# A change to a kernel

A Trainium2 kernel in raw Bass. Each change is traced through the code before it is run; then its result is given, and at the end why.

## The inputs

From the reference program:

~~~python
D_MODEL = 2048
BATCH = 1
SEQ = 256
DEPTH = 1
EPS = 1e-6
CHUNK = 128
A_GROUPS = 8
A_WIDTH = 1024
A_GROUP_DIM = A_WIDTH // A_GROUPS
B_WIDTH = 1024
SHORT_CONV = 3
ATTN_HEADS = 8
ATTN_HEAD_DIM = 128
C_WIDTH = ATTN_HEADS * ATTN_HEAD_DIM
IDX_HEADS = 16
IDX_HEAD_DIM = 64
TOPK_MAX = 256
Q_BLOCK = 128
NUM_BUCKETS = 32
MAX_DISTANCE = 128
NEG_INF = -1e30
SECTION_SIZES = (
    A_WIDTH, A_WIDTH, A_WIDTH,
    B_WIDTH, B_WIDTH, B_WIDTH, B_WIDTH,
    C_WIDTH, C_WIDTH, C_WIDTH, C_WIDTH,
    IDX_HEADS * IDX_HEAD_DIM, IDX_HEAD_DIM, IDX_HEADS,
    D_MODEL, D_MODEL, D_MODEL,
)
IN_COLS = 18512
kernel_name = "hybrid_gated_sgu_shortconv_dsa"
_drawn_inputs = setup_inputs
def setup_inputs(seed: int = 0) -> dict:
    key = jax.random.key(seed)
    ks = jax.random.split(key, 14)
    f32 = jnp.float32
    nrm = lambda k, shape, s: jax.random.normal(k, shape, f32) * s
    return {
        "x": nrm(ks[0], (BATCH, SEQ, D_MODEL), 1.0),
        "norm_g": 1.0 + nrm(ks[1], (DEPTH, D_MODEL), 0.02),
        "w_in": nrm(ks[2], (DEPTH, D_MODEL, IN_COLS), D_MODEL ** -0.5),
        "a_ws": nrm(ks[3], (DEPTH, A_GROUPS, CHUNK, CHUNK), CHUNK ** -0.5),
        "a_b": 1.0 + nrm(ks[4], (DEPTH, A_GROUPS, CHUNK), 0.1),
        "b_conv": nrm(ks[5], (DEPTH, SHORT_CONV, B_WIDTH), SHORT_CONV ** -0.5),
        "p_a": nrm(ks[6], (DEPTH, A_WIDTH, D_MODEL), A_WIDTH ** -0.5),
        "p_b": nrm(ks[7], (DEPTH, B_WIDTH, D_MODEL), B_WIDTH ** -0.5),
        "p_c": nrm(ks[8], (DEPTH, C_WIDTH, D_MODEL), C_WIDTH ** -0.5),
        "w_o": nrm(ks[9], (DEPTH, D_MODEL, D_MODEL), D_MODEL ** -0.5),
        "rel_bias": nrm(ks[10], (NUM_BUCKETS, ATTN_HEADS), 0.5),
        "final_g": 1.0 + nrm(ks[11], (D_MODEL,), 0.02),
    }
def setup_inputs(seed=0):
    import zlib
    import numpy as np
    out = dict(_drawn_inputs(seed))
    spreads = {}
    factors = {'norm_g': 3.01, 'final_g': 8.444, 'a_b': 5.079, 'rel_bias': 4.338}
    for name, (base, spread) in spreads.items():
        noise = np.random.default_rng([zlib.crc32(name.encode()), seed]).standard_normal(out[name].shape)
        drawn = base * np.exp(spread * noise) if base else spread * noise
        out[name] = __import__('jax').numpy.asarray(drawn.astype(out[name].dtype))
    for name, factor in factors.items():
        out[name] = (out[name] * factor).astype(out[name].dtype)
    return out
~~~

## The kernel

This version passes the check below. Parts that the changes do not touch are left out, as marked.

~~~python
from contextlib import ExitStack
import concourse.bass as bass
from concourse import mybir
F32 = mybir.dt.float32
F32R = mybir.dt.float32r
ACT = mybir.ActivationFunctionType
ALU = mybir.AluOpType
AX_X = mybir.AxisListType.X
P = 128
SEQ = 256
D = 2048
T = SEQ // P
KD = D // P
WIDTH = 1024
KW = WIDTH // P
HEADS = 8
IDX_HEADS = 16
IDX_DIM = 64
TOPK = 64
BUCKETS = 32
MAX_DISTANCE = 128
TAPS = 3
EPS = 1e-6
NEG = -1e30
TAKEN = -3e38
SCALE = float(P) ** -0.5
N = 512
RING = 4
KS = 2
SUB = KD // KS
SUBP = KW // KS
A_U, A_V, A_Z = 0, 1024, 2048
B_G, B_C, B_X, B_Z = 3072, 4096, 5120, 6144
C_Q, C_K, C_V, C_Z = 7168, 8192, 9216, 10240
I_Q, I_K = 11264, 12288
G_A, G_B, G_C = 12368, 14416, 16464
IKW = IDX_DIM + IDX_HEADS
PHASE1 = [(C_Z, 2), (I_Q, 2)]
PHASE2 = [(C_Q, 6), (B_G, 2)]
# ... lines 40 to 52 left out
SUBO = SUBP0 + 4 * 3 * SUBP
SUBS = SUBO + 4 * SUB
CH1, CH2, CH3, CH4, CH5, CH6, CH7, CHP, CHO = 1, 5, 13, 15, 19, 27, 35, 37, 49
Q, K, V, BG, BX, BZ = 0, 2, 4, 6, 8, 10
EARLY = 12
CZ, IQ, BC, AZ, YB, AU, AV, GB, GC, GA = 0, 2, 2, 2, 2, 4, 6, 6, 10, 14
KEEP = 18
def trunk(nc, x, norm_g, w_in, a_ws, a_b, b_conv, p_a, p_b, p_c, w_o, rel_bias, final_g,
          identity, flip, buckets, out):
    table_dram = nc.dram_tensor("bias_table", (HEADS, N), F32).ap()
# ... lines 63 to 67 left out
    with ExitStack() as ctx:
        def sb(name, shape, dt=F32):
            return ctx.enter_context(nc.sbuf_tensor(name, shape, dt))
        def sem(name):
            return ctx.enter_context(nc.semaphore(name))
# ... lines 73 to 75 left out
        hh = sb("hh", [P, KD, SEQ], F32R)
        hl = sb("hl", [P, KD, SEQ], F32R)
        guard = nc.sbuf_tensor("early", [P, T, EARLY * N], F32)
        early = guard.__enter__()
# ... lines 80 to 82 left out
        keep = sb("keep", [P, T, KEEP * N])
        ws_t = sb("ws_t", [P, KW, P])
        ident = sb("ident", [P, P])
# ... lines 86 to 89 left out
        stats = sb("stats", [P, 48])
        psum = ctx.enter_context(nc.psum_tensor("psum", [P, 8, N], F32))
        acc = [psum[:, t] for t in range(T)]
        bank = [psum[:, 2 + i] for i in range(6)]
        acc_p = [[psum[:, T * b + t] for t in range(T)] for b in range(3)]
        bank_m = [psum[:, 6 + i] for i in range(2)]
        def section(buf, slot, n=2):
            return buf[:, :, slot * N:(slot + n) * N]
        def chunk(buf, slot, t):
            return buf[:, t, bass.ds(slot * N, N)]
        def block(buf, slot, i):
            return buf[:, :, bass.ds(slot * N + i * P, P)]
        def blk(ap):
            return ap.rearrange("p (a c) -> p a c", c=P)
        x_s = section(keep, 4, 4)
        squared = section(keep, 0, 4)
        xg = section(keep, 12, 4)
        g_row = early[0:1, 1, 0:D]
        ones = early[0:1, 1, 2048:2048 + P]
        g_all = [psum[:, i] for i in (7, 6, 1, 0)]
        g_s = keep[:, 0, 8 * N:12 * N]
        diag = early[:, 1, 2560:2560 + T * P].rearrange("p (t c) -> p t c", t=T)
        ikw_acc = psum[0:IKW, 7, 0:SEQ]
        ws_s = early[:, 0, 0:KW * P]
        small = early[:, 0, 2048:2048 + P]
        onehot = early[0:BUCKETS, 0, 2560:2560 + N]
        rel = early[0:BUCKETS, 0, 3072:3072 + HEADS]
        table = early[0:HEADS, 0, 3584:3584 + N]
        flip_s = early[:, 0, 4096:4096 + P]
        iw_s = early[IDX_DIM:IKW, 0, 4608:4608 + SEQ]
        bias_rev = keep[:, 1, 8 * N:12 * N]
        bias = keep[:, 0, 8 * N:12 * N].rearrange("p (h s) -> p h s", h=HEADS)
        bias_m = keep[:, 0, 12 * N:18 * N].rearrange("p (h s) -> p h s", h=HEADS)
        score = keep[:, 0, 4 * N:4 * N + 384]
# ... lines 124 to 132 left out
        prob_t = keep[:, 1, 16 * N:16 * N + 384]
        nmax, rowsum, rrow = stats[:, 16:18], stats[:, 18:20], stats[:, 20:22]
        cg_s = early[:, 0, 0:N].rearrange("p (w t c) -> p w t c", w=2, t=T)
        conv_y = early[:, 0, N:N + SEQ]
        wsg = early[:, 0, 2 * N:2 * N + P]
        merged = section(keep, 0, 1)
        part = section(keep, 1, 1)
        x_o = section(keep, 2, 4)
        fg_all = keep[:, 0, 10 * N:14 * N]
        y_out = section(keep, 14, 4)
        ssq = stats[:, 24:32].rearrange("p (t c) -> p t c", t=T)
        var, root, inv, tmp2 = stats[:, 32:34], stats[:, 34:36], stats[:, 36:38], stats[:, 38:40]
        scratch = stats[:, 40:41]
        x_loaded = [sem(f"x_loaded{i}") for i in range(2 * T)]
        g_loaded = sem("g_loaded")
        ident_loaded, small_loaded = sem("ident_loaded"), sem("small_loaded")
        raw_loaded = [sem(f"raw_loaded{s}") for s in range(RING)]
        high_split = sem("high_split")
        low_split = sem("low_split")
        sub_used = sem("sub_used")
        tile0_done = sem("tile0_done")
        evac = [sem(f"evac{t}") for t in range(T)]
        sq_done, var_done, root_done = sem("sq_done"), sem("var_done"), sem("root_done")
        norm_step = sem("norm_step")
        const_ready, g_ready, g_copied, diag_ready = sem("const_ready"), sem("g_ready"), sem("g_copied"), sem("diag_ready")
        xt_done, hh_ready, hl_ready = sem("xt_done"), sem("hh_ready"), sem("hl_ready")
        xg_ready = [sem(f"xg_ready{t}") for t in range(T)]
        iws_ready, iwt_done, iw_ready = sem("iws_ready"), sem("iwt_done"), sem("iw_ready")
        small_done, small_ready, ws_masked = sem("small_done"), sem("small_ready"), sem("ws_masked")
        table_done, table_ready, table_stored = sem("table_done"), sem("table_ready"), sem("table_stored")
        bias_loaded, bias_done, bias_ready = sem("bias_loaded"), sem("bias_done"), sem("bias_ready")
        iq_ready, iqt_done, iqt_ready = sem("iq_ready"), sem("iqt_done"), sem("iqt_ready")
        index_done, relu_ready, score_step = sem("index_done"), sem("relu_ready"), sem("score_step")
        score_masked, top_step, mask_ready, bias_masked = sem("score_masked"), sem("top_step"), sem("mask_ready"), sem("bias_masked")
        silu_ready, gate_step = sem("silu_ready"), sem("gate_step")
        qk_ready, qkt_done, qkt_ready, logit_done = sem("qk_ready"), sem("qkt_done"), sem("qkt_ready"), sem("logit_done")
        soft_step, prob_ready, probt_done, probt_ready = sem("soft_step"), sem("prob_ready"), sem("probt_done"), sem("probt_ready")
        pv_done, yc_step = sem("pv_done"), sem("yc_step")
        cg_ready, cgt_done, conv_step = sem("cg_ready"), sem("cgt_done"), sem("conv_step")
# ... lines 172 to 181 left out
        def _(sp):
            for i in range(2 * T):
                t, half = i // 2, slice((i % 2) * WIDTH, (i % 2 + 1) * WIDTH)
                sp.dma_start(x_s[:, t, half], x_v[:, t, half]).then_inc(x_loaded[i], 16)
            for n in range(2):
                sp.dma_start(raw[:, n, 0:KW * IKW].rearrange("p (k c) -> p k c", k=KW),
                             w_in_v[:, n * KW:(n + 1) * KW, I_K:I_K + IKW]).then_inc(raw_loaded[n], 16)
            def load(n, slot, k0, weights, col):
                sp.wait_ge(low_split, n - RING + 1)
                sp.dma_start(raw[:, slot].rearrange("p (k c) -> p k c", k=KS),
                             weights[:, k0:k0 + KS, bass.ds(col, N)]).then_inc(raw_loaded[slot], 16)
# ... lines 193 to 219 left out
                t, half = i % T, slice((i // T) * WIDTH, (i // T + 1) * WIDTH)
                sp.wait_ge(y_ready[t], i // T + 1)
                sp.dma_start(out_v[:, t, half], y_out[:, t, half]).then_inc(stored, 16)
            sp.wait_ge(stored, 16 * 2 * T)
        @block_.gpsimd
        def _(pool):
            pool.dma_start(rel, rel_bias).then_inc(small_loaded, 16)
            pool.dma_start(small[0:KW], a_b[0]).then_inc(small_loaded, 16)
            pool.dma_start(small[KW:KW + TAPS * KW], b_conv[0].rearrange("r (k c) -> (r k) c", c=P)).then_inc(small_loaded, 16)
            pool.dma_start(onehot, buckets).then_inc(small_loaded, 16)
            pool.dma_start(flip_s, flip).then_inc(small_loaded, 16)
            pool.dma_start(ws_s.rearrange("p (g s) -> p g s", g=KW), a_ws[0].rearrange("g t s -> t g s")).then_inc(small_loaded, 16)
            for i in range(4):
                c = slice(i * N, (i + 1) * N)
                if i % 2 == 0:
                    pool.wait_ge(x_loaded[2 + i // 2], 16)
                pool.wait_ge(g_copied, i + 1)
                pool.tensor_tensor(xg[:, 1, c], x_s[:, 1, c], g_s[:, c], ALU.mult).then_inc(xg_ready[1], 1)
            pool.wait_ge(table_ready, 1)
            pool.dma_start(table_dram, table).then_inc(table_stored, 16)
            pool.wait_ge(table_stored, 16)
            pool.dma_start(bias_rev.rearrange("p (h s) -> p h s", h=HEADS),
                           bass.AP(table_dram.tensor, 0, [[1, P], [N, HEADS], [1, SEQ]])).then_inc(bias_loaded, 16)
            pool.wait_ge(small_ready, 4)
            pool.affine_select(out=ws_t[:], in_=ws_t[:], compare_op=ALU.is_ge, fill=0.0, base=0,
                               pattern=[[0, KW], [1, P]], channel_multiplier=-1).then_inc(ws_masked, 1)
            pool.wait_ge(score_step, 1 + 4 * HEADS)
            for i, c in enumerate((0, SEQ)):
                pool.affine_select(out=score[:, c:c + P], in_=score[:, c:c + P], compare_op=ALU.is_ge, fill=NEG,
                                   base=0, pattern=[[-1, P]], channel_multiplier=1).then_inc(score_masked, 1)
            pool.wait_ge(mask_ready, 1)
            for c in (0, SEQ):
                pool.affine_select(out=mask[:, c:c + P], in_=mask[:, c:c + P], compare_op=ALU.is_ge, fill=NEG,
                                   base=0, pattern=[[-1, P]], channel_multiplier=1).then_inc(bias_masked, 1)
            pool.wait_ge(bias_masked, 2)
            pool.wait_ge(bias_ready, 4)
            for h in range(HEADS):
                pool.tensor_tensor(bias_m[:, h, 0:P], bias[:, h, P:SEQ], mask[:, 0:P], ALU.add).then_inc(bias_masked, 1)
                pool.tensor_tensor(bias_m[:, h, P:], bias[:, h], mask[:, P:], ALU.add).then_inc(bias_masked, 1)
            pool.wait_ge(fg_loaded, 16)
            for j in range(4):
                for t in range(T):
                    c = slice(j * N, (j + 1) * N)
                    pool.wait_ge(xo_ready[t], j + 1)
                    pool.tensor_tensor(y_out[:, t, c], x_o[:, t, c], fg_all[:, c], ALU.mult).then_inc(xf_ready, 1)
        @block_.scalar
        def _(act):
            def split(n, slot, turn, width=KS * N):
                act.wait_ge(raw_loaded[slot], 16 * (turn + 1))
                act.copy(wh[:, slot, 0:width], raw[:, slot, 0:width]).then_inc(high_split, 1)
            def split_ahead(base, it, per, g):
                act.wait_ge(sub_used, base + per * it + g + 1)
                split(0, (SUB1 + g) % RING, (base - SUB1) // RING + (per // RING) * it + (SUB1 + g) // RING + 1)
            def move(q, dst):
                act.wait_ge(tile0_done, q)
                act.copy(dst, acc[0]).then_inc(evac[0], 1)
            act.dma_start(g_row, norm_g).then_inc(g_loaded, 16)
            act.dma_start(ident[:], identity).then_inc(ident_loaded, 16)
            act.wait_ge(const_ready, 2)
            act.activation(scratch, tmp2[:, 0:1], ACT.Sqrt)
            for t in range(T):
                for i in range(2):
                    if t == 0:
                        for c in range(2 * i, 2 * i + 2):
                            act.wait_ge(g_ready, c + 1)
                            act.copy(g_s[:, c * N:(c + 1) * N], g_all[c]).then_inc(g_copied, 1)
                    act.wait_ge(x_loaded[2 * t + i], 16)
                    half = slice(i * WIDTH, (i + 1) * WIDTH)
                    act.activation(squared[:, t, half], x_s[:, t, half], ACT.Square,
                                   accum_out=ssq[:, t, i:i + 1]).then_inc(sq_done, 1)
                act.wait_ge(var_done, 2 * t + 2)
                act.activation(root[:, t:t + 1], var[:, t:t + 1], ACT.Sqrt).then_inc(root_done, 1)
            for i in range(2 * KD // 4):
                t, k = i // 4, 4 * (i % 4)
                if i == 4:
                    for n in range(2):
                        split(n, n, 0, KW * IKW)
                act.wait_ge(xt_done, i + 1)
                act.copy(hh[:, k:k + 4, t * P:(t + 1) * P], blk(bank[i % 4])).then_inc(hh_ready, 1)
            for n in range(2, 4):
                split(n, n, 0)
            act.wait_ge(sub_used, 1)
            split(4, 0, 1)
            act.wait_ge(sub_used, 2)
            act.mul(iw_s, ikw_acc[IDX_DIM:IKW], IDX_HEADS ** -0.5 * IDX_DIM ** -0.5).then_inc(iws_ready, 1)
            act.copy(ik_t[0:IDX_DIM], ikw_acc[0:IDX_DIM]).then_inc(evac[0], 1)
            split(5, 1, 1)
            act.wait_ge(small_done, 3)
            act.copy(ab_t[:], bank[1][:, 0:KW]).then_inc(small_ready, 1)
            act.copy(conv_t[:], bank[1][:, KW:KW + TAPS * KW].rearrange("p (r k) -> p r k", r=TAPS)).then_inc(small_ready, 1)
            for i in range(2):
                act.copy(ws_t[:, 4 * i:4 * i + 4], blk(bank[2 + i])).then_inc(small_ready, 1)
            act.wait_ge(table_done, 1)
            act.copy(table, bank[4][0:HEADS]).then_inc(table_ready, 1)
            act.wait_ge(iwt_done, 1)
            act.copy(iw[:], bank[0][:, 0:T * IDX_HEADS].rearrange("p (t h) -> p t h", t=T)).then_inc(iw_ready, 1)
            with act.Fori(0, 4) as c:
                for g in range(SUB):
# ... lines 318 to 321 left out
            for i in range(4):
                act.copy(keep[:, 0, (8 + i) * N:(9 + i) * N], bank[i]).then_inc(bias_ready, 1)
            with act.Fori(0, 8) as c:
                for g in range(SUB):
                    if g == 0:
                        act.copy(iq_s, block(keep, IQ, c)).then_inc(iq_ready, 1)
                    if g == 2:
                        act.wait_ge(iqt_done, c + 1)
                        act.copy(iq_t, bank[0][:, 0:SEQ]).then_inc(iqt_ready, 1)
                    if g == 4:
                        act.wait_ge(index_done, c + 1)
# ... lines 333 to 337 left out
            for c in range(2):
                for g in range(SUB):
                    if c == 0 and g == 1:
                        act.activation(section(keep, CZ), section(keep, CZ), ACT.Silu).then_inc(silu_ready, 1)
                    if g == SUB - 1:
                        move(CH3 + c, chunk(keep, BC + c, 0))
# ... lines 344 to 350 left out
            act.wait_ge(evac[0], CH5)
            act.activation(section(early, BZ), section(early, BZ), ACT.Silu).then_inc(silu_ready, 1)
            with act.Fori(0, 8) as c:
                for g in range(SUB):
                    if g == 0:
                        for w, slot in enumerate((Q, K)):
                            act.copy(qk_s[:, w], block(early, slot, c)).then_inc(qk_ready, 1)
                    if g == 2:
                        act.wait_ge(qkt_done, c + 1)
                        act.copy(qk_t, bank[0]).then_inc(qkt_ready, 1)
                    if g == 4:
                        act.wait_ge(soft_step, 4 * c + 4)
# ... lines 363 to 369 left out
            act.wait_ge(evac[0], CH6)
            act.activation(section(keep, AZ), section(keep, AZ), ACT.Silu).then_inc(silu_ready, 1)
            with act.Fori(0, 8) as c:
                for g in range(SUB):
                    if g == 0:
                        for w, slot in enumerate((BX, BG)):
                            act.copy(cg_s[:, w], block(early, slot, c)).then_inc(cg_ready, 1)
                    if g == 3:
                        act.copy(wsg, ws_t[:, bass.ds(c, 1)].rearrange("p a t -> p (a t)")).then_inc(wsg_ready, 1)
                    if g == SUB - 1:
                        move(CH6 + c, chunk(keep, GC + c, 0))
                    split_ahead(SUB6, c, SUB, g)
            for c in range(2):
                for g in range(SUB):
                    n = SUB * c + g
                    if n % 2:
                        i = n // 2
                        act.wait_ge(yt_done, i + 1)
                        act.copy(yh[:, 2 * i:2 * i + 2], bank[i % 2].rearrange("p (k t) -> p k t", k=2)).then_inc(yh_ready, 1)
                    if n % 4 == 2:
                        k = n // 2 - 1
# ... lines 391 to 400 left out
            def high_merged(j, i):
                act.wait_ge(mt_done, 2 * j + i + 1)
                act.copy(hh[:, bass.ds(4 * j + 2 * i, 2)], bank_m[i].rearrange("p (k t) -> p k t", k=2)).then_inc(mh_ready, 1)
            def outputs(j, first):
                for n in range(3 * SUBP):
                    if n % SUBP == 0:
                        gate = (GC, GA, GB)[n // SUBP]
                        here = keep[:, :, bass.ds((gate + j) * N, N)]
                        act.activation(here, here, ACT.Sigmoid).then_inc(sig_ready, 1)
                    if n in (2, 3) and not first:
                        high_merged(j - 1, n - 2)
                    split_ahead(SUBP0, j, 3 * SUBP, n)
# ... lines 413 to 415 left out
            def squares(j):
                for t in range(T):
                    act.wait_ge(xo_ready[t], j + 1)
                    act.activation(part[:, t], x_o[:, t, bass.ds(j * N, N)], ACT.Square,
                                   accum_out=ssq[:, t, bass.ds(j, 1)]).then_inc(ssq_ready, 1)
# ... lines 421 to 433 left out
            squares(3)
            act.wait_ge(var_done, 2 * T + 1)
            act.activation(root, var, ACT.Sqrt).then_inc(root_done, 1)
            act.wait_ge(xf_ready, 4 * T)
            act.wait_ge(inv_ready, T + 1)
# ... lines 439 to 442 left out
        def _(dve):
            def split(n, slot, width=KS * N):
                dve.wait_ge(high_split, n + 1)
                dve.tensor_tensor(wl[:, slot, 0:width], raw[:, slot, 0:width], wh[:, slot, 0:width].bitcast(F32),
                                  ALU.subtract).then_inc(low_split, 1)
            def split_ahead(base, it, per, g):
                split(base + per * it + g + RING, (SUB1 + g) % RING)
            def move(q, last, dst):
                dve.wait_ge(sub_used, last + 1)
                dve.tensor_copy(dst, acc[1]).then_inc(evac[1], 1)
            steps, invs = [0], [0]
            def rsqrt(cols):
                v, r, i, s = (a[:, cols] for a in (var, root, inv, tmp2))
                for op in (lambda: dve.reciprocal(i, r),
                           lambda: dve.tensor_tensor(s, i, i, ALU.mult),
                           lambda: dve.tensor_tensor(s, s, v, ALU.mult),
                           lambda: dve.tensor_scalar(s, s, -0.5, 1.5, ALU.mult, ALU.add)):
                    op().then_inc(norm_step, 1)
                    steps[0] += 1
                    dve.wait_ge(norm_step, steps[0])
                invs[0] += 1
                dve.tensor_tensor(i, i, s, ALU.mult).then_inc(inv_ready, 1)
                dve.wait_ge(inv_ready, invs[0])
            dve.memset(tmp2, 1.0).then_inc(const_ready, 1)
            dve.memset(ones, 1.0).then_inc(const_ready, 1)
            def variance(t):
                dve.wait_ge(sq_done, 2 * t + 1)
                dve.tensor_scalar(tmp2[:, t:t + 1], ssq[:, t, 0:1], 1.0 / D, EPS, ALU.mult, ALU.add).then_inc(var_done, 1)
                dve.wait_ge(sq_done, 2 * t + 2)
                dve.wait_ge(var_done, 2 * t + 1)
                dve.scalar_tensor_tensor(var[:, t:t + 1], ssq[:, t, 1:2], 1.0 / D, tmp2[:, t:t + 1],
                                         ALU.mult, ALU.add).then_inc(var_done, 1)
            def diagonal(t):
                dve.wait_ge(root_done, t + 1)
                dve.wait_ge(var_done, 2 * t + 2)
                rsqrt(slice(t, t + 1))
                if t == 0:
                    dve.wait_ge(ident_loaded, 16)
                dve.tensor_scalar(diag[:, t], ident[:], inv[:, t:t + 1], None, ALU.mult).then_inc(diag_ready, 1)
            dve.wait_ge(const_ready, 2)
            for i in range(4):
                c = slice(i * N, (i + 1) * N)
                if i % 2 == 0:
                    dve.wait_ge(x_loaded[i // 2], 16)
                dve.wait_ge(g_copied, i + 1)
                dve.tensor_tensor(xg[:, 0, c], x_s[:, 0, c], g_s[:, c], ALU.mult).then_inc(xg_ready[0], 1)
                if i == 1:
                    variance(0)
                if i == 2:
                    diagonal(0)
            variance(1)
            diagonal(1)
            for i in range(2 * KD // 4):
                t, k = i // 4, 4 * (i % 4)
                if i == 4:
                    for n in range(2):
                        split(n, n, KW * IKW)
                dve.wait_ge(hh_ready, i + 1)
                dve.tensor_tensor(hl[:, k:k + 4, t * P:(t + 1) * P], blk(bank[i % 4]),
                                  hh[:, k:k + 4, t * P:(t + 1) * P].bitcast(F32), ALU.subtract).then_inc(hl_ready, 1)
            for n in range(2, 4):
                split(n, n)
            split(4, 0)
            dve.wait_ge(evac[0], 1)
            dve.tensor_copy(ik_t[IDX_DIM:P], ik_t[0:IDX_DIM]).then_inc(evac[1], 1)
            split(5, 1)
            dve.memset(score, 0.0).then_inc(score_step, 1)
            with dve.Fori(0, 4) as c:
                for g in range(SUB):
                    if g == SUB - 1:
                        move(0, SUB1 + SUB * c + g, chunk(keep, CZ + c, 1))
                    split_ahead(SUB1, c, SUB, g)
            with dve.Fori(0, 8) as c:
                for g in range(SUB):
                    if g == 5:
                        for h in range(2):
                            dve.wait_ge(relu_ready, 2 * c + h + 1)
                            for t, s in enumerate((slice(0, P), slice(P, 384))):
                                if t == 0:
                                    dve.wait_ge(score_step, 4 * c + 2 * h + 1)
                                dve.scalar_tensor_tensor(score[:, s], relu[:, h, s], iw[:, t, bass.ds(2 * c + h, 1)],
                                                         score[:, s], ALU.mult, ALU.add).then_inc(score_step, 1)
                    if g == SUB - 1:
                        move(0, SUB2 + SUB * c + g, chunk(early, c, 1))
# ... lines 527 to 541 left out
            dve.wait_ge(top_step, 2 * 2 * TOPK // 8)
            dve.tensor_scalar(mask, score, 0.5 * TAKEN, NEG, ALU.is_gt, ALU.mult).then_inc(mask_ready, 1)
            with dve.Fori(0, 4) as c:
                for g in range(SUB):
# ... lines 546 to 549 left out
            dve.wait_ge(evac[1], CH5)
            dve.tensor_tensor(section(early, BX), section(early, BX), section(keep, BC), ALU.mult).then_inc(gate_step, 1)
            dve.wait_ge(silu_ready, 2)
            dve.tensor_tensor(section(early, BG), section(early, BG), section(early, BZ), ALU.mult).then_inc(gate_step, 1)
            dve.wait_ge(bias_masked, 2 + 2 * HEADS)
            with dve.Fori(0, 8) as c:
                for g in range(SUB):
                    if g == 3:
                        dve.wait_ge(logit_done, c + 1)
                        dve.scalar_tensor_tensor(logit, bank[1][:, 0:384], SCALE,
                                                 bias_m[:, bass.ds(c, 1)].rearrange("p a s -> p (a s)"),
                                                 ALU.mult, ALU.add).then_inc(soft_step, 1)
                        dve.wait_ge(soft_step, 4 * c + 1)
                        dve.reduce_max(tmp2[:, 0:1], logit[:, 0:P], AX_X).then_inc(soft_step, 1)
                        dve.reduce_max(tmp2[:, 1:2], logit[:, P:], AX_X).then_inc(soft_step, 1)
                        dve.wait_ge(soft_step, 4 * c + 3)
                        dve.tensor_scalar(nmax, tmp2, -1.0, None, ALU.mult).then_inc(soft_step, 1)
                    if g == 5:
                        dve.wait_ge(probt_done, c + 1)
# ... lines 569 to 571 left out
                    if g == 7:
                        dve.wait_ge(pv_done, c + 1)
                        dve.wait_ge(yc_step, 3 * c + 1)
                        for t in range(T):
                            here = keep[:, t, bass.ds(CZ * N + c * P, P)]
                            dve.scalar_tensor_tensor(here, bank[3][:, t * P:(t + 1) * P], rrow[:, t:t + 1], here,
                                                     ALU.mult, ALU.mult).then_inc(yc_step, 1)
                    if g == SUB - 1:
                        move(0, SUB5 + SUB * c + g, chunk(keep, AZ + c, 1))
                    split_ahead(SUB5, c, SUB, g)
            dve.wait_ge(silu_ready, 3)
            dve.tensor_tensor(section(keep, AU), section(keep, AU), section(keep, AZ), ALU.mult).then_inc(gate_step, 1)
            dve.wait_ge(gate_step, 3)
            with dve.Fori(0, 8) as c:
                for g in range(SUB):
                    if g == 2:
                        dve.wait_ge(cgt_done, c + 1)
                        tap = [conv_t[:, r, bass.ds(c, 1)] for r in range(TAPS)]
                        dve.tensor_scalar(conv_y, bank[0][:, 0:SEQ], tap[2], None, ALU.mult).then_inc(conv_step, 1)
                        for r in range(1, TAPS):
                            dve.wait_ge(conv_step, 4 * c + r)
# ... lines 593 to 625 left out
            def low_merged(j, i):
                dve.wait_ge(mh_ready, 2 * j + i + 1)
                here = bass.ds(4 * j + 2 * i, 2)
                dve.tensor_tensor(hl[:, here], bank_m[i].rearrange("p (k t) -> p k t", k=2), hh[:, here].bitcast(F32),
                                  ALU.subtract).then_inc(ml_ready, 1)
            def outputs(j, first):
                for n in range(3 * SUBP):
                    if n in (2, 3) and not first:
                        low_merged(j - 1, n - 2)
                    if n % SUBP == SUBP - 1:
# ... lines 636 to 639 left out
                        dve.wait_ge(tile0_done, CHP + 3 * j + b)
                        dve.tensor_tensor(dst[:, 0], acc_p[b][0], keep[:, 0, bass.ds((gate + j) * N, N)], ALU.mult).then_inc(evac[0], 1)
                        dve.wait_ge(sub_used, SUBP0 + 3 * SUBP * j + n + 1)
                        dve.tensor_tensor(dst[:, 1], acc_p[b][1], keep[:, 1, bass.ds((gate + j) * N, N)], ALU.mult).then_inc(evac[1], 1)
                        for t in range(T if b else 0):
                            dve.wait_ge(evac[t], CHP + 3 * j + b + 1)
# ... lines 646 to 653 left out
            def residual(j, t):
                here = x_o[:, t, bass.ds(j * N, N)]
                dve.tensor_tensor(here, psum[:, bass.ds(T * j + t, 1)].rearrange("p a n -> p (a n)"), here,
                                  ALU.add).then_inc(xo_ready[t], 1)
# ... lines 658 to 679 left out
            dve.wait_ge(ssq_ready, T * 4)
            dve.reduce_sum(tmp2, ssq, AX_X).then_inc(norm_step, 1)
            steps[0] += 1
            dve.wait_ge(norm_step, steps[0])
            dve.tensor_scalar(var, tmp2, 1.0 / D, EPS, ALU.mult, ALU.add).then_inc(var_done, 1)
            dve.wait_ge(root_done, T + 1)
            dve.wait_ge(var_done, 2 * T + 1)
            rsqrt(slice(0, T))
            dve.wait_ge(xf_ready, 4 * T)
            for i in range(2):
                here = y_out[:, 1, i * WIDTH:(i + 1) * WIDTH]
                dve.tensor_scalar(here, here, inv[:, 1:2], None, ALU.mult).then_inc(y_ready[1], 1)
        @block_.tensor
        def _(pe):
            def product(n, slot, g, last, high, low, k0, q, width=N, ks=KS, free=None, dst=acc):
                pe.wait_ge(low_split, n + 1)
                w_h, w_l = (w[:, slot, 0:ks * width].rearrange("p (k c) -> p k c", k=ks) for w in (wh, wl))
                for t in range(T):
# ... lines 698 to 700 left out
                    for j in range(ks):
                        h, l = high[:, k0 + j, tok], low[:, k0 + j, tok]
                        start, stop = g == 0 and j == 0, last and j == ks - 1
                        to = dst[t][:, 0:width]
                        pe.matmul(to, h, w_h[:, j], start=start, stop=False)
                        pe.matmul(to, h, w_l[:, j], start=False, stop=False)
                        mm = pe.matmul(to, l, w_h[:, j], start=False, stop=stop)
                    if last and t == 0:
                        mm.then_inc(tile0_done, 1)
                mm.then_inc(sub_used, 1)
            def transpose(dst, src):
                return pe.transpose(dst, src, ident[:])
            pe.wait_ge(const_ready, 2)
            pe.wait_ge(g_loaded, 16)
            for i in range(4):
                pe.matmul(g_all[i], ones, g_row[:, i * N:(i + 1) * N], start=True, stop=True).then_inc(g_ready, 1)
            for i in range(2 * KD // 4):
                t, k = i // 4, 4 * (i % 4)
                if k == 0:
                    pe.wait_ge(diag_ready, t + 1)
                pe.wait_ge(xg_ready[t], i % 4 + 1)
                if t == 1:
                    pe.wait_ge(hl_ready, i - 3)
                for j in range(4):
                    mm = pe.matmul(bank[i % 4][:, j * P:(j + 1) * P], xg[:, t, (k + j) * P:(k + j + 1) * P], diag[:, t],
                                   start=True, stop=True)
                mm.then_inc(xt_done, 1)
            for k in range(KD):
                n, i = k // KW, k % KW
                if i == 0:
                    pe.wait_ge(low_split, n + 1)
                if k % 4 == 0:
                    pe.wait_ge(hl_ready, KD // 4 + k // 4 + 1)
                w_h, w_l = (w[:, n, i * IKW:(i + 1) * IKW] for w in (wh, wl))
                pe.matmul(ikw_acc, w_h, hh[:, k], start=k == 0, stop=False)
                pe.matmul(ikw_acc, w_l, hh[:, k], start=False, stop=False)
                mm = pe.matmul(ikw_acc, w_h, hl[:, k], start=False, stop=k == KD - 1)
                if k == KW - 1:
                    mm.then_inc(sub_used, 1)
            mm.then_inc(sub_used, 1)
            some = KW + TAPS * KW
            pe.wait_ge(small_loaded, 16 * 6)
            pe.transpose(bank[1][:, 0:some], small[0:some], ident[0:some, 0:some]).then_inc(small_done, 1)
            for i in range(2):
                for j in range(4):
                    mm = transpose(bank[2 + i][:, j * P:(j + 1) * P], ws_s[:, (4 * i + j) * P:(4 * i + j + 1) * P])
                mm.then_inc(small_done, 1)
            pe.matmul(bank[4][0:HEADS], rel, onehot, start=True, stop=True).then_inc(table_done, 1)
            pe.wait_ge(iws_ready, 1)
            for t in range(T):
                mm = pe.transpose(bank[0][:, t * IDX_HEADS:(t + 1) * IDX_HEADS], iw_s[:, t * P:(t + 1) * P],
                                  ident[IDX_DIM:IKW, IDX_DIM:IKW])
            mm.then_inc(iwt_done, 1)
            with pe.Fori(0, 4) as c:
                for g in range(SUB):
# ... lines 756 to 758 left out
            for i in range(4):
                mm = pe.matmul(bank[i], flip_s, bias_rev[:, i * N:(i + 1) * N], start=True, stop=True)
            mm.then_inc(bias_done, 1)
            with pe.Fori(0, 8) as c:
                for g in range(SUB):
                    product(SUB2 + SUB * c + g, (SUB1 + g) % RING, g, g == SUB - 1, hh, hl, KS * g, CH2 + c, free=evac)
                    if g == 1:
                        pe.wait_ge(bias_ready, 4)
                        pe.wait_ge(iq_ready, c + 1)
                        for t in range(T):
                            mm = transpose(bank[0][:, t * P:(t + 1) * P], iq_s[:, t])
                        mm.then_inc(iqt_done, 1)
                    if g == 3:
                        pe.wait_ge(iqt_ready, c + 1)
                        for h in range(2):
                            half = slice(h * IDX_DIM, (h + 1) * IDX_DIM)
                            pe.matmul(bank[1 + h][:, 0:P], iq_t[half, 0:P], ik_t[half, 0:P], start=True, stop=True)
                            mm = pe.matmul(bank[1 + h][:, P:384], iq_t[half, P:SEQ], ik_t[half], start=True, stop=True)
                        mm.then_inc(index_done, 1)
            for c in range(2):
                for g in range(SUB):
# ... lines 780 to 783 left out
            with pe.Fori(0, 8) as c:
                for g in range(SUB):
                    product(SUB5 + SUB * c + g, (SUB1 + g) % RING, g, g == SUB - 1, hh, hl, KS * g, CH5 + c, free=evac)
                    if g == 1:
                        pe.wait_ge(qk_ready, 2 * c + 2)
                        for w in range(2):
                            for t in range(T):
                                mm = transpose(bank[0][:, (2 * w + t) * P:(2 * w + t + 1) * P], qk_s[:, w, t])
                        mm.then_inc(qkt_done, 1)
                    if g == 2:
                        pe.wait_ge(qkt_ready, c + 1)
                        pe.matmul(bank[1][:, 0:P], qk_t[:, 0:P], qk_t[:, SEQ:SEQ + P], start=True, stop=True)
                        pe.matmul(bank[1][:, P:384], qk_t[:, P:SEQ], qk_t[:, SEQ:], start=True,
                                  stop=True).then_inc(logit_done, 1)
                    if g == 4:
                        pe.wait_ge(prob_ready, 2 * c + 2)
                        for i in range(3):
                            mm = transpose(bank[2][:, i * P:(i + 1) * P], prob[:, i * P:(i + 1) * P])
                        mm.then_inc(probt_done, 1)
                    if g == 6:
                        pe.wait_ge(probt_ready, c + 1)
# ... lines 805 to 807 left out
                        pe.matmul(bank[3][:, P:SEQ], prob_t[:, SEQ:384], v[1], start=False,
                                  stop=True).then_inc(pv_done, 1)
            with pe.Fori(0, 8) as c:
                for g in range(SUB):
# ... lines 812 to 836 left out
            def transpose_merged(j):
                pe.wait_ge(merge_ready, T * j + T)
                for i in range(2):
                    for k in range(2):
                        for t in range(T):
                            mm = transpose(bank_m[i][:, (2 * k + t) * P:(2 * k + t + 1) * P],
                                           merged[:, t, (2 * i + k) * P:(2 * i + k + 1) * P])
                    mm.then_inc(mt_done, 1)
            def outputs(j, first):
                for n in range(3 * SUBP):
                    b, g = n // SUBP, n % SUBP
                    free = evac if b == 0 or not first else None
                    product(SUBP0 + 3 * SUBP * j + n, (SUB1 + n) % RING, g, g == SUBP - 1, yh, yl,
                            b * KW + KS * g, CHP + 3 * j + b - (0 if first else 2), free=free, dst=acc_p[b])
                    if n == 1 and not first:
                        transpose_merged(j - 1)
# ... lines 853 to 856 left out
            def acc_o(j):
                return [psum[:, bass.ds(T * j + t, 1)].rearrange("p a n -> p (a n)") for t in range(T)]
# ... lines 859 to 868 left out
def yl_after(i):
    n = 2 * i + 1
    return (n + 1) // 2 + (n + 2) // 4
_INS = ['x', 'norm_g', 'w_in', 'a_ws', 'a_b', 'b_conv', 'p_a', 'p_b', 'p_c', 'w_o', 'rel_bias', 'final_g']
def _constants():
    import numpy as np
    eye = np.eye(P, dtype=np.float32)
    dist = np.maximum(SEQ - 1 - np.arange(N), 0)
    exact = BUCKETS // 2
    large = exact + (np.log(np.maximum(dist, 1) / exact) / np.log(MAX_DISTANCE / exact) * (BUCKETS - exact)).astype(np.int64)
    bucket = np.where(dist < exact, dist, np.minimum(large, BUCKETS - 1))
    onehot = (np.arange(BUCKETS)[:, None] == bucket[None]).astype(np.float32)
    return {"identity": eye, "flip": np.ascontiguousarray(eye[::-1]), "buckets": onehot}
def kernel(**inputs):
    import numpy as np
    import concourse.bacc as bacc
    from concourse.bass_utils import run_bass_kernel_spmd
    nc = bacc.Bacc("TRN2", target_bir_lowering=False, num_devices=1)
    arrays = {name: np.ascontiguousarray(inputs[name]) for name in _INS}
    arrays.update(_constants())
    args = [nc.dram_tensor(name, a.shape, F32, kind="ExternalInput").ap() for name, a in arrays.items()]
    out = nc.dram_tensor("out", (1, SEQ, D), F32, kind="ExternalOutput").ap()
    trunk(nc, *args, out)
    r = run_bass_kernel_spmd(nc, [arrays], core_ids=[0])
    return r.results[0]["out"]
~~~

## The check

Each version is built for the chip and then run in the instruction-level simulator with its race detector on. The run must end, and the outputs must be finite and agree with the reference within bounds. A version can fail by a data race, a semaphore race, a deadlock, NaN or inf, wrong values, a read of memory that it has not written, or a refusal by the build. The simulator fills memory that was never written with NaN and refuses most reads of bytes that still belong to an earlier tile.

## Change 1, to the kernel above

~~~diff
--- before.py
+++ after.py
@@ -24,6 +24,7 @@
 NEG = -1e30
 TAKEN = -3e38
 SCALE = float(P) ** -0.5
+WARM_UP = 16
 N = 512
 RING = 4
 KS = 2
@@ -103,12 +104,11 @@
             return ap.rearrange("p (a c) -> p a c", c=P)
         x_s = section(keep, 4, 4)
         squared = section(keep, 0, 4)
-        xg = section(keep, 12, 4)
-        g_row = early[0:1, 1, 0:D]
-        ones = early[0:1, 1, 2048:2048 + P]
-        g_all = [psum[:, i] for i in (7, 6, 1, 0)]
-        g_s = keep[:, 0, 8 * N:12 * N]
-        diag = early[:, 1, 2560:2560 + T * P].rearrange("p (t c) -> p t c", t=T)
+        diag = early[:, 1, 0:T * P].rearrange("p (t c) -> p t c", t=T)
+        g_s = early[0:KD, 1, N:N + P]
+        g_t = early[:, 1, 2 * N:2 * N + KD]
+        one = early[:, 1, 3 * N:3 * N + 1]
+        scratch = early[:, 1, 3 * N + 1:3 * N + 2]
         ikw_acc = psum[0:IKW, 7, 0:SEQ]
         ws_s = early[:, 0, 0:KW * P]
         small = early[:, 0, 2048:2048 + P]
@@ -142,7 +142,6 @@
         y_out = section(keep, 14, 4)
         ssq = stats[:, 24:32].rearrange("p (t c) -> p t c", t=T)
         var, root, inv, tmp2 = stats[:, 32:34], stats[:, 34:36], stats[:, 36:38], stats[:, 38:40]
-        scratch = stats[:, 40:41]
         x_loaded = [sem(f"x_loaded{i}") for i in range(2 * T)]
         g_loaded = sem("g_loaded")
         ident_loaded, small_loaded = sem("ident_loaded"), sem("small_loaded")
@@ -154,9 +153,8 @@
         evac = [sem(f"evac{t}") for t in range(T)]
         sq_done, var_done, root_done = sem("sq_done"), sem("var_done"), sem("root_done")
         norm_step = sem("norm_step")
-        const_ready, g_ready, g_copied, diag_ready = sem("const_ready"), sem("g_ready"), sem("g_copied"), sem("diag_ready")
+        const_ready, gt_done, gt_ready, diag_ready = sem("const_ready"), sem("gt_done"), sem("gt_ready"), sem("diag_ready")
         xt_done, hh_ready, hl_ready = sem("xt_done"), sem("hh_ready"), sem("hl_ready")
-        xg_ready = [sem(f"xg_ready{t}") for t in range(T)]
         iws_ready, iwt_done, iw_ready = sem("iws_ready"), sem("iwt_done"), sem("iw_ready")
         small_done, small_ready, ws_masked = sem("small_done"), sem("small_ready"), sem("ws_masked")
         table_done, table_ready, table_stored = sem("table_done"), sem("table_ready"), sem("table_stored")
@@ -229,12 +227,6 @@
             pool.dma_start(onehot, buckets).then_inc(small_loaded, 16)
             pool.dma_start(flip_s, flip).then_inc(small_loaded, 16)
             pool.dma_start(ws_s.rearrange("p (g s) -> p g s", g=KW), a_ws[0].rearrange("g t s -> t g s")).then_inc(small_loaded, 16)
-            for i in range(4):
-                c = slice(i * N, (i + 1) * N)
-                if i % 2 == 0:
-                    pool.wait_ge(x_loaded[2 + i // 2], 16)
-                pool.wait_ge(g_copied, i + 1)
-                pool.tensor_tensor(xg[:, 1, c], x_s[:, 1, c], g_s[:, c], ALU.mult).then_inc(xg_ready[1], 1)
             pool.wait_ge(table_ready, 1)
             pool.dma_start(table_dram, table).then_inc(table_stored, 16)
             pool.wait_ge(table_stored, 16)
@@ -273,29 +265,32 @@
             def move(q, dst):
                 act.wait_ge(tile0_done, q)
                 act.copy(dst, acc[0]).then_inc(evac[0], 1)
-            act.dma_start(g_row, norm_g).then_inc(g_loaded, 16)
             act.dma_start(ident[:], identity).then_inc(ident_loaded, 16)
-            act.wait_ge(const_ready, 2)
-            act.activation(scratch, tmp2[:, 0:1], ACT.Sqrt)
+            act.dma_start(g_s, norm_g.rearrange("o (k c) -> (o k) c", c=P)).then_inc(g_loaded, 16)
+            act.wait_ge(const_ready, 1)
+            act.activation(scratch, one, ACT.Sqrt)
             for t in range(T):
                 for i in range(2):
-                    if t == 0:
-                        for c in range(2 * i, 2 * i + 2):
-                            act.wait_ge(g_ready, c + 1)
-                            act.copy(g_s[:, c * N:(c + 1) * N], g_all[c]).then_inc(g_copied, 1)
                     act.wait_ge(x_loaded[2 * t + i], 16)
                     half = slice(i * WIDTH, (i + 1) * WIDTH)
                     act.activation(squared[:, t, half], x_s[:, t, half], ACT.Square,
                                    accum_out=ssq[:, t, i:i + 1]).then_inc(sq_done, 1)
                 act.wait_ge(var_done, 2 * t + 2)
                 act.activation(root[:, t:t + 1], var[:, t:t + 1], ACT.Sqrt).then_inc(root_done, 1)
+                if t == 0:
+                    act.wait_ge(gt_done, 1)
+                    act.copy(g_t, bank[5][:, 0:KD]).then_inc(gt_ready, 1)
+            act.wait_ge(gt_ready, 1)
             for i in range(2 * KD // 4):
                 t, k = i // 4, 4 * (i % 4)
                 if i == 4:
                     for n in range(2):
                         split(n, n, 0, KW * IKW)
                 act.wait_ge(xt_done, i + 1)
-                act.copy(hh[:, k:k + 4, t * P:(t + 1) * P], blk(bank[i % 4])).then_inc(hh_ready, 1)
+                for j in range(4):
+                    last = act.activation(hh[:, k + j, t * P:(t + 1) * P], bank[i % 4][:, j * P:(j + 1) * P], ACT.Copy,
+                                        scale=g_t[:, k + j:k + j + 1])
+                last.then_inc(hh_ready, 1)
             for n in range(2, 4):
                 split(n, n, 0)
             act.wait_ge(sub_used, 1)
@@ -463,8 +458,7 @@
                 invs[0] += 1
                 dve.tensor_tensor(i, i, s, ALU.mult).then_inc(inv_ready, 1)
                 dve.wait_ge(inv_ready, invs[0])
-            dve.memset(tmp2, 1.0).then_inc(const_ready, 1)
-            dve.memset(ones, 1.0).then_inc(const_ready, 1)
+            dve.memset(one, 1.0).then_inc(const_ready, 1)
             def variance(t):
                 dve.wait_ge(sq_done, 2 * t + 1)
                 dve.tensor_scalar(tmp2[:, t:t + 1], ssq[:, t, 0:1], 1.0 / D, EPS, ALU.mult, ALU.add).then_inc(var_done, 1)
@@ -479,27 +473,23 @@
                 if t == 0:
                     dve.wait_ge(ident_loaded, 16)
                 dve.tensor_scalar(diag[:, t], ident[:], inv[:, t:t + 1], None, ALU.mult).then_inc(diag_ready, 1)
-            dve.wait_ge(const_ready, 2)
-            for i in range(4):
-                c = slice(i * N, (i + 1) * N)
-                if i % 2 == 0:
-                    dve.wait_ge(x_loaded[i // 2], 16)
-                dve.wait_ge(g_copied, i + 1)
-                dve.tensor_tensor(xg[:, 0, c], x_s[:, 0, c], g_s[:, c], ALU.mult).then_inc(xg_ready[0], 1)
-                if i == 1:
-                    variance(0)
-                if i == 2:
-                    diagonal(0)
-            variance(1)
-            diagonal(1)
+            variance(0)
+            diagonal(0)
+            dve.wait_ge(gt_ready, 1)
             for i in range(2 * KD // 4):
                 t, k = i // 4, 4 * (i % 4)
+                if i == 1:
+                    variance(1)
+                    diagonal(1)
                 if i == 4:
                     for n in range(2):
                         split(n, n, KW * IKW)
                 dve.wait_ge(hh_ready, i + 1)
-                dve.tensor_tensor(hl[:, k:k + 4, t * P:(t + 1) * P], blk(bank[i % 4]),
-                                  hh[:, k:k + 4, t * P:(t + 1) * P].bitcast(F32), ALU.subtract).then_inc(hl_ready, 1)
+                for j in range(4):
+                    last = dve.scalar_tensor_tensor(hl[:, k + j, t * P:(t + 1) * P], bank[i % 4][:, j * P:(j + 1) * P],
+                                                    g_t[:, k + j:k + j + 1],
+                                                    hh[:, k + j, t * P:(t + 1) * P].bitcast(F32), ALU.mult, ALU.subtract)
+                last.then_inc(hl_ready, 1)
             for n in range(2, 4):
                 split(n, n)
             split(4, 0)
@@ -710,19 +700,19 @@
                 mm.then_inc(sub_used, 1)
             def transpose(dst, src):
                 return pe.transpose(dst, src, ident[:])
-            pe.wait_ge(const_ready, 2)
+            pe.wait_ge(ident_loaded, 16)
+            for i in range(WARM_UP):
+                transpose(bank[4][:, 0:P], ident[:])
             pe.wait_ge(g_loaded, 16)
-            for i in range(4):
-                pe.matmul(g_all[i], ones, g_row[:, i * N:(i + 1) * N], start=True, stop=True).then_inc(g_ready, 1)
+            pe.transpose(bank[5][:, 0:KD], g_s, ident[0:KD, 0:KD]).then_inc(gt_done, 1)
             for i in range(2 * KD // 4):
                 t, k = i // 4, 4 * (i % 4)
                 if k == 0:
                     pe.wait_ge(diag_ready, t + 1)
-                pe.wait_ge(xg_ready[t], i % 4 + 1)
                 if t == 1:
                     pe.wait_ge(hl_ready, i - 3)
                 for j in range(4):
-                    mm = pe.matmul(bank[i % 4][:, j * P:(j + 1) * P], xg[:, t, (k + j) * P:(k + j + 1) * P], diag[:, t],
+                    mm = pe.matmul(bank[i % 4][:, j * P:(j + 1) * P], x_s[:, t, (k + j) * P:(k + j + 1) * P], diag[:, t],
                                    start=True, stop=True)
                 mm.then_inc(xt_done, 1)
             for k in range(KD):
~~~

### Trace

1. The diff, hunk by hunk.
   - Constants: `WARM_UP = 16`.
   - Views: `xg`, `g_row`, `ones` and `g_all` go. In `early[:, 1]`, `diag` moves to columns 0:256, `g_s` becomes `[16, 128]` at 512:640, `g_t` `[128, 16]` at 1024:1040, `one` at 1536, `scratch` at 1537 (it leaves `stats`).
   - Semaphores: `g_ready`, `g_copied` and `xg_ready` go; `gt_done` and `gt_ready` come.
   - Pool: the four `xg` products for t = 1 go, with waits on `x_loaded[2..3]` and `g_copied`.
   - ACT: loads `g_s`, warms the Sqrt table from `one`, copies `g_t` out of `bank[5]` after t = 0, and writes `hh` by four scaled Copy activations per bank.
   - DVE: one memset; the `xg` products go; `variance(1)` and `diagonal(1)` move into the transpose loop at `i == 1`; `hl` comes from `scalar_tensor_tensor`.
   - PE: sixteen warm-up transposes into `bank[4]` (PSUM bank 6), the gain transpose into `bank[5]` (bank 7), then matmuls that read `x_s` in place of `xg`.

2. Views. Do the new ones overlap? Columns 0:256, 512:640, 1024:1040, 1536 and 1537 of `early[:, 1]` are disjoint, and the Pool DMAs of the same phase go to `early[:, 0]`. Later writers of these columns of `early[:, 1]`, such as `move(0, ..., chunk(early, c, 1))`, come on DVE after its last read of `g_t`, and after `sub_used` counts that PE reaches only past its reads of `diag`. No overlap in time appears.

3. Removed waits. PE loses `pe.wait_ge(xg_ready[t], i % 4 + 1)`, which stood for `x_loaded`. Who orders the `x_s` read now? PE waits on `diag_ready` t+1. DVE gives it after `root_done` t+1, ACT gives that after `var_done` 2t+2, and DVE gives that after `sq_done` 2t+2. Both squares followed `act.wait_ge(x_loaded[2 * t + i], 16)`. All of tile t is therefore in place, by that chain.

   The overwrite side: `dve.memset(score, 0.0)` lands on `x_s` slot 4, t = 0. It comes after DVE's `hh_ready` 8, which rests on `xt_done` 8, so the matmuls have finished.

4. PE's new start. `pe.wait_ge(ident_loaded, 16)` precedes the warm-up reads of `ident`. Bank 6 has no reader until `table_done`, which follows a later PE matmul into it, and the Trainium skill's TensorE page says matmuls start and complete in program order. The gain transpose takes `[16, 128]` with `ident[0:KD, 0:KD]` and writes `[128, 16]`; `g_loaded` covers its source. ACT reads bank 7 after `gt_done`. The next PE writes there, `ikw_acc`, come after `hl_ready` 5, which follows that ACT copy through `gt_ready`. Bank 7 has no collision.

5. New operands. The Copy activation takes a `[128, 1]` SBUF scale and a PSUM input; the ScalarE page allows pointer scale operands and PSUM inputs. In `scalar_tensor_tensor` only `bank[...]` is in PSUM, the scalar and `hh` are in SBUF, so the limit of one PSUM tensor input is kept. Values: ACT gives round(acc·g) and DVE gives acc·g − hh, which is the high/low split the products expect. The norm gain moves from before the transpose to after it, per partition of the transposed tile; `g_t[:, k + j]` holds gain (k+j)·128 + p, which matches row block k+j.

6. ACT before its `hh` loop, by hand.
   - `const_ready` 1 arrives from `dve.memset(one, 1.0)`.
   - t = 0: two squares take `sq_done` to 2. `act.wait_ge(var_done, 2 * t + 2)` wants 2. After `root_done` 1, ACT waits for `gt_done` 1, which PE gives with no dependence on DVE, then takes `gt_ready` to 1.
   - t = 1: two squares take `sq_done` to 4. Now `act.wait_ge(var_done, 2 * t + 2)` wants 4.
   - Only after that come `root_done` 2, `act.wait_ge(gt_ready, 1)` and the loop whose trip i = 0 gives `hh_ready` 1.

7. DVE over the same stretch.
   - `variance(0)`: `sq_done` 1, first inc, then `sq_done` 2, second inc; `var_done` = 2.
   - `diagonal(0)`: `root_done` 1, `rsqrt`, `ident_loaded`, then `diag_ready` = 1.
   - `dve.wait_ge(gt_ready, 1)` passes.
   - Loop i = 0: the test `if i == 1:` is false, so `variance(1)` is not issued. The next line is `dve.wait_ge(hh_ready, i + 1)`, wanting `hh_ready` 1.
   - Loop i = 1 would issue `variance(1)`, which raises `var_done` to 3 and then 4.

8. Can `hh_ready` reach 1 before `var_done` reaches 4? The only `hh_ready` increments at this stage are `last.then_inc(hh_ready, 1)` in ACT's loop, placed after the whole `for t in range(T)` loop. ACT's program sits at the wait for `var_done` 4 with the value at 2. The only source of increments 3 and 4 is `variance(1)` on DVE, whose program sits at `hh_ready` 1 with the value at 0. Each waits on an instruction behind the other's wait.

9. Could another engine break that cycle? PE has `diag_ready` 1 and runs i = 0..3, taking `xt_done` to 4; at i = 4 it waits for `diag_ready` 2, which is behind the same DVE wait. Pool waits on `table_ready`, and SP's later loads wait on `low_split`, both behind ACT or DVE. No other printed line increments `hh_ready` or `var_done` early: the remaining `var_done` increment is in the final normalisation, far later on DVE. These stretches of ACT and DVE are printed without a gap. The earlier form issued `variance(1)` and `diagonal(1)` before the loop, so DVE did not meet `hh_ready` first.

10. Remaining places. Only the fourth of each group of four activations or DVE operations increments. ScalarE and VectorE queues are strict FIFO by the PSUM page, so the last finishing is taken to cover the three in front of it; this carries a small doubt, but nothing reaches it, since the first such group on ACT lies behind the stuck wait. Left-out lines of `product` and `outputs` come later and do not bear on this.

11. Weighing. The views, the moved `x_s` reads and the banks hold. The move of `variance(1)` and `diagonal(1)` to `i == 1` closes a cycle between ACT and DVE that depends on no timing: ACT at `var_done` 4, DVE at `hh_ready` 1. It is met on every schedule before the first `hh` tile is written. The forecast is a deadlock.

Verdict before the run: it deadlocks (chance of passing: 2 in 100).

### Result

The version deadlocked.

~~~text
DeadlockException: Deadlock detected!
simulate(): machine quiescent with 11 timeline(s) still parked — deadlock:
  Core 0: DVE waits for ACT, ACT waits for DVE.
  The program has branches, so an instruction said to be still to come may never run.
  Core 0: DVE is stuck at I-2146 (TensorScalarPtr, kernel.py:489): hh_ready (Sem126) is 0 and must be >= 1. ACT I-1159 (Activation, kernel.py:291) would add 1, but comes 5 instructions after I-1153, where ACT is stuck; 7 more instructions would add to it.
  Core 0: ACT is stuck at I-1153 (Activation, kernel.py:279): var_done (Sem118) is 2 and must be >= 4. DVE I-2151 (TensorScalarPtr, kernel.py:464) would add 1, but comes 4 instructions after I-2146, where DVE is stuck; 2 more instructions would add to it.
  Core 0: SP is stuck at I-61 (DMACopy, kernel.py:189): low_split (Sem112) is 0 and must be >= 1. DVE I-2184 (TensorTensor, kernel.py:441) would add 1, but comes 26 instructions after I-2146, where DVE is stuck; 121 more instructions would add to it.
  Core 0: PE is stuck at I-3192 (Eve
~~~

## Trying a fix

Step 8 found this cycle. The message confirms it: DVE at kernel.py:489 needs `hh_ready` 1 and sees 0; ACT at line 279 needs `var_done` 4 and sees 2. The repair must issue `variance(1)` before DVE's first `hh_ready` wait; `i == 0` does so.

~~~diff
--- before.py
+++ after.py
@@ -479,5 +479,5 @@
             for i in range(2 * KD // 4):
                 t, k = i // 4, 4 * (i % 4)
-                if i == 1:
+                if i == 0:
                     variance(1)
                     diagonal(1)
~~~

DVE now raises `var_done` to 4 and meets `root_done` 2 before it wants `hh_ready` 1, so ACT reaches its `hh` loop and PE gets `diag_ready` 2. No count or address changes. The remaining risk is what the deadlock hid: one increment per four ACT or DVE operations, scaled Copy values, and left-out uses of the moved views. In-order engines make the first likely safe. Chance of passing: 86 in 100.

The patched version passed the check.

The pass confirms that the cycle is gone and no second fault showed; the patched version was not run on a chip. The patch cures the fault; on DVE, `variance(1)` and `diagonal(1)` again stand ahead of tile 0's first `hl` group, as in the kernel before the change, and the rest of the change stays. The try's "must issue" is too strong: ACT could instead give its first `hh_ready` before it waits for `var_done` 4.

## Why change 1 failed

Each engine runs its program in order, so two engines deadlock when each one's increment lies behind its own wait for the other's; the rule comes from the code and the message. Before the change, `variance(1)` and `diagonal(1)` preceded DVE's loop, which made ACT's second-trip wait safe. A chip would hang too (not run); the Trainium skill's hang guide lists unsatisfiable waits as a cause.

The trace in hindsight. Steps 6 to 8 decided it, and they hold. The message's counts of further increments agree with step 9: together with the instruction that the message names each time, those to `hh_ready` are the eight trips of ACT's loop, and those to `var_done` are the two of `variance(1)` and the one of the final normalisation. Step 10's reading, that the fourth operation's increment covers the three before it, rested on an inference from strict FIFO; the patched version keeps those groups and passes, which settles it for the simulator only. The left-out lines of `product` and `outputs` carried no weight in the deadlock.

To carry over. When a change moves a producer block behind a wait of its own engine, for instance into a later trip of a loop, check that the partner engine does not wait for that block, directly or through another engine, before it issues the increment that this wait needs; move both halves of the handshake together, or keep the block ahead of that wait.
